# A change to a kernel

A Trainium2 kernel in raw Bass. Each change is traced through the code before it is run; then its result is given, and at the end why.

## The inputs

From the reference program:

~~~python
D_MODEL = 1024
BATCH = 1
SEQ = 256
DEPTH = 1
POOL_WINDOWS = (2, 4, 8, 16)
POOL_WIDTH = D_MODEL // 2
POOL_GROUP = POOL_WIDTH // len(POOL_WINDOWS)
HEAD_DIM = 64
N_HEADS = (D_MODEL // 2) // HEAD_DIM
N_KV_HEADS = 2
ATTN_WIDTH = N_HEADS * HEAD_DIM
KV_WIDTH = N_KV_HEADS * HEAD_DIM
WINDOW = 128
BLOCK = 128
ROPE_THETA = 500000.0
ROT_DIM = HEAD_DIM // 4
MIX_WIDTH = POOL_WIDTH + ATTN_WIDTH
IN_WIDTH = POOL_WIDTH + ATTN_WIDTH + 2 * KV_WIDTH
D_FF = 2816
EPS = 1e-6
NEG_INF = -1e30
CHUNK = 64
Q_BLOCK = 128
N_MEM = 256
SSD_HEADS = 16
SSD_HEAD_DIM = 64
SSD_D_INNER = SSD_HEADS * SSD_HEAD_DIM
SSD_GROUPS = 4
SSD_STATE = 128
SSD_CONV = 4
SSD_XBC = SSD_D_INNER + 2 * SSD_GROUPS * SSD_STATE
MLA_HEADS = 16
MLA_Q_RANK = 384
MLA_KV_RANK = 256
MLA_NOPE = 64
MLA_ROPE = 32
MLA_V = 64
ROPE_THETA_2 = 10000.0
MIX_WIDTH_2 = SSD_D_INNER + MLA_HEADS * MLA_V
IN_SSD = SSD_D_INNER + SSD_XBC + SSD_HEADS
IN_MLA = MLA_Q_RANK + MLA_KV_RANK + MLA_ROPE
MEM_HEADS = 4
def setup_inputs(seed=0):
    out = dict(first_inputs(seed))
    for name, value in second_inputs(seed + 1).items():
        if name != "x":
            out[name + "_2"] = value
    return out
def setup_inputs(seed=0):
    import zlib
    import numpy as np
    out = dict(_drawn_inputs(seed))
    spreads = {}
    factors = {'sinks': 5.391,
     'ffn2_post': 3.181,
     'norm_mix_w_2': 4.384,
     'ssd_conv_b_2': 8.0,
     'ssd_norm_w_2': 6.729,
     'mla_q_norm_w_2': 8.0,
     'mla_kv_norm_w_2': 8.0,
     'norm_memx_w_2': 8.0,
     'norm_mem_w_2': 8.0,
     'norm_ffn_w_2': 6.183,
     'ffn_conv_b_2': 26.319,
     'norm_final_w_2': 22.069,
     'ssd_d_2': 24.293}
    for name, (base, spread) in spreads.items():
        noise = np.random.default_rng([zlib.crc32(name.encode()), seed]).standard_normal(out[name].shape)
        drawn = base * np.exp(spread * noise) if base else spread * noise
        out[name] = __import__('jax').numpy.asarray(drawn.astype(out[name].dtype))
    for name, factor in factors.items():
        out[name] = (out[name] * factor).astype(out[name].dtype)
    return out
~~~

## The kernel

This version passes the check below. Parts that the changes do not touch are left out, as marked.

~~~python
from contextlib import ExitStack
import numpy as np
import concourse.bass as bass
from concourse import mybir
F32 = mybir.dt.float32
F32R = mybir.dt.float32r
BF16 = mybir.dt.bfloat16
I32 = mybir.dt.int32
ACT = mybir.ActivationFunctionType
ALU = mybir.AluOpType
AX = mybir.AxisListType
P = 128
TT = 2
S = TT * P
D = 1024
# ... lines 16 to 21 left out
HEADS, HD = 8, 64
THETA1, ROT1 = 500000.0, 16
SH, SP_, SG, SN = 16, 64, 4, 128
THETA2, ROT2 = 10000.0, 32
MH, NOPE, ROPE, MV = 16, 64, 32, 64
QK = NOPE + ROPE
# ... lines 28 to 37 left out
LAYERS = [("f0", 3 * NCH), ("win", 5), ("wout", 4), ("f1", 3 * NCH), ("in2", 15), ("qup", 3),
          ("kvup", 2), ("out_ssd", 4), ("out_mla", 4), ("mk", 4), ("mv", 4), ("mq", 4), ("mo", 4),
          ("f2", 3 * NCH)]
U0, _n = {}, 0
for _name, _k in LAYERS:
    U0[_name] = _n
# ... lines 44 to 62 left out
WINDOWS = [(0, (0, 1, 2, 3)), (0, (4, 5, 6, 7)), (1, (0, 1)), (1, (2, 3)), (1, (4, 5)), (1, (6, 7))]
# ... lines 64 to 81 left out
def col(name):
    if name == "ffn1_pre":
        return COL_F0
    t, r, _ = ROWS[name]
# ... lines 86 to 92 stand in the diff
    c[:, C_ID:C_ID + P] = np.eye(P)
    c[:, C_TRI:C_TRI + P] = i[:, None] <= i[None, :]
    c[:, C_GT:C_GT + P] = i[:, None] > i[None, :]
    t = np.arange(S)
    for g, w in enumerate(POOL_WINDOWS):
        m = ((t[:, None] <= t[None, :]) & (t[:, None] > t[None, :] - w)) / np.minimum(t + 1, w)[None, :]
        m = m - np.eye(S)
        at = C_BAND + g * 384
        c[:, at:at + S] = m[:P]
        c[:, at + S:at + 384] = m[P:, P:]
    c[:, C_MASK:C_MASK + P] = np.where(i[None, :] > i[:, None], 0.0, NEG)
    c[:, C_MASK + P:C_MASK + 2 * P] = np.where(i[None, :] <= i[:, None], 0.0, NEG)
# ... lines 105 to 110 stand in the diff
        q[t, :, t * P:t * P + 64] = 1.0
        k[t, :, t * P + 64:(t + 1) * P] = NEG
    return c, np.stack([q, k]).reshape(2, 2, MH * S)
def two_blocks(nc, a, consts, mla_rows, out):
    with ExitStack() as ctx:
        def sb(name, shape, dt=F32):
            return ctx.enter_context(nc.sbuf_tensor(name, shape, dt))
        def sem(name):
            return ctx.enter_context(nc.semaphore(name))
# ... lines 120 to 131 left out
        cst = sb("cst", [P, C_N])
        cols = sb("cols", [P, NCOLS + KT])
        rows_f0 = sb("rows_f0", [KT, P])
        ident_bf = sb("ident_bf", [P, P], BF16)
        mask_bf = sb("mask_bf", [P, 2 * P], BF16)
# ... lines 137 to 146 left out
        NA = TT * NFREQ
        ang = sb("ang", [P, 2, TT, NFREQ])
        turns = sb("turns", [P, 2, TT, NFREQ])
        trig = sb("trig", [P, 2, TT, NFREQ])
# ... lines 151 to 154 left out
        head_rows = sb("head_rows", [P, 3, SH])
# ... lines 156 to 161 left out
        sm = sb("sm", [P, 12, TT * SH])
        (mx3, neg3, sum3, rec3) = (sb(n, [P, MEMH * TT]) for n in ("mx3", "neg3", "sum3", "rec3"))
        with ExitStack() as under_arena:
            under_arena.enter_context(nc.sbuf_tensor("below_spare", [P, 10592], F32))
# ... lines 166 to 171 stand in the diff
            if len(dims) == 2:
                return v.rearrange("p (a b) -> p a b", a=dims[0])
            if len(dims) == 3:
                return v.rearrange("p (a b c) -> p a b c", a=dims[0], b=dims[1])
            return v
# ... lines 177 to 188 left out
        probT1 = [view(at, 512) for at in (7936, 9728)]
        w_pool_sb = view(8704, 4, P)
        pool_scale = view(9216, 512)
        zg = view(0, TT, D)
        tail = view(2048, TT, TAILW)
        xbcT = view(3424, 16, S)
        xbc_in = [view(7520 + i * 1024, TT, 512) for i in range(2)]
# ... lines 196 to 205 stand in the diff
        o2 = view(7520, TT, D)
        k_tok = view(9568, TT, MH, QK)
        v_tok = view(12640, TT, MH * MV)
        kT2 = view(14688, MH, S)
# ... lines 210 to 219 left out
        ps = ctx.enter_context(nc.psum_tensor("ps", [P, 8, 512], F32))
        dn = ps[:, 4:8, :].rearrange("p (t h) n -> p t (h n)", t=TT)
        y_banks = ps[:, 6:8, :].rearrange("p b n -> p (b n)")
        sums_of = lambda name: ssq_mla if name == "mla" else ssq
        factors_of = lambda name: rstd_mla if name == "mla" else rstd
        def banks(b, n):
            return ps[:, b:b + n, :].rearrange("p b n -> p (b n)")
# ... lines 227 to 232 stand in the diff
        def bh(ap, n):
            return ap.unsqueeze(1).broadcast_to([ap.shape[0], n] + list(ap.shape[1:]))
        weights_in = [sem(f"weights_in{i}") for i in range(RING)]
        (rounded, resid, unit_used) = map(sem, ("rounded", "resid", "unit_used"))
        x_in = [sem(f"x_in{t}") for t in range(TT)]
        (small_in, pos_in, ident_in, rows_in, gain_in, mem_in, mask_rows_in, out_written) = map(sem, (
            "small_in", "pos_in", "ident_in", "rows_in", "gain_in", "mem_in", "mask_rows_in", "out_written"))
        (cols_ps, cols_ready, consts_bf, half_ready, exp_warm) = map(sem, (
            "cols_ps", "cols_ready", "consts_bf", "half_ready", "exp_warm"))
        (ang_ready, trig_ready) = map(sem, ("ang_ready", "trig_ready"))
        (ssq_done, rstd_done, scaled, xt_ps, xt_hi, xt_lo) = map(sem, (
            "ssq_done", "rstd_done", "scaled", "xt_ps", "xt_hi", "xt_lo"))
        (gu_ps, silu_done, s_ready, hT_ps, hT_hi_done, hT_lo_done) = map(sem, (
            "gu_ps", "silu_done", "s_ready", "hT_ps", "hT_hi_done", "hT_lo_done"))
        (end_hT_ps, end_hT_hi, end_hT_lo, half_done) = map(sem, (
            "end_hT_ps", "end_hT_hi", "end_hT_lo", "half_done"))
        (first_rounded, first_resid) = map(sem, ("first_rounded", "first_resid"))
        (u_ready, uT_ps, taps_ready, tap2, tap1, tap0, conv_silu, conv_s) = map(sem, (
            "u_ready", "uT_ps", "taps_ready", "tap2", "tap1", "tap0", "conv_silu", "conv_s"))
        (post_ssq_done, post_sum_done, post_rstd_done, post_t, x_half, x_ready) = map(sem, (
            "post_ssq_done", "post_sum_done", "post_rstd_done", "post_t", "x_half", "x_ready"))
        (z1_act, z1_dve, pool_half, dT_ps, dT_ready, pool_ps, pool_ready) = map(sem, (
            "z1_act", "z1_dve", "pool_half", "dT_ps", "dT_ready", "pool_ps", "pool_ready"))
        (rope1_done, qT1_ps, kT1_ps, qT1_ready, kT1_ready) = map(sem, (
            "rope1_done", "qT1_ps", "kT1_ps", "qT1_ready", "kT1_ready"))
        (sc1_ps, neg1_ready, p1_ready, arg1_ready, sexp1_ready, pT1_ps, pT1_act, pT1_dve, o1_ps, o1_ready) = map(sem, (
            "sc1_ps", "neg1_ready", "p1_ready", "arg1_ready", "sexp1_ready", "pT1_ps", "pT1_act", "pT1_dve", "o1_ps",
            "o1_ready"))
        (wa_factor0, wa_scaled0) = map(sem, ("wa_factor0", "wa_scaled0"))
        (sc_ps, negm_ready, p_ready, pT_ps, pT_ready, o_ps, o_ready) = map(sem, (
# ... lines 263 to 268 stand in the diff
            "off_read", "side_added", "y0_read", "zs_ready", "skip_added"))
        (xs_ps, xs_tok_ready, xdt_ready, skip_ready, xd_end_ready, steps_ready, dm_ps, dm_exp, dm_masked, y_ps,
         off_ps, y_ready) = map(sem, ("xs_ps", "xs_tok_ready", "xdt_ready", "skip_ready", "xd_end_ready",
                                      "steps_ready", "dm_ps", "dm_exp", "dm_masked", "y_ps", "off_ps", "y_ready"))
        (q2_act, q2_dve, kv_ps, kv_act, kv_dve, k_rope_done, k_rope_spread, rope2_done, mT_ps, mT_act,
         mT_dve) = map(sem, ("q2_act", "q2_dve", "kv_ps", "kv_act", "kv_dve", "k_rope_done",
                             "k_rope_spread", "rope2_done", "mT_ps", "mT_act", "mT_dve"))
        (m_act, m_dve, m3_act, m3_dve) = map(sem, ("m_act", "m_dve", "m3_act", "m3_dve"))
        pT3_act = sem("pT3_act")
        (q3_ready, sc3_ps, neg3_ready, p3_ready, pT3_ps, pT3_ready, o3_ps, o3_ready, o3T_ps, o3_hi, o3_lo) = map(sem, (
            "q3_ready", "sc3_ps", "neg3_ready", "p3_ready", "pT3_ps", "pT3_ready", "o3_ps", "o3_ready", "o3T_ps",
            "o3_hi", "o3_lo"))
        (act_step, dve_step, pool_step) = map(sem, ("act_step", "dve_step", "pool_step"))
# ... lines 282 to 303 left out
        def heads_of(w, v):
            t, heads = WINDOWS[w]
            return v[:, t * HEADS + heads[0]:t * HEADS + heads[-1] + 1]
# ... lines 307 to 311 left out
        POST_SCALE = {"f0": 2.0, "wout": 1.0, "f1": 2.0, "final": 1.0}
# ... lines 313 to 322 left out
        def width(u):
            if u == U0["in2"] + 10:
                return 8 * (IN2 - 3584)
            if U0["qup"] <= u < U0["kvup"]:
# ... lines 327 to 338 left out
        block = ctx.enter_context(nc.Block())
# ... lines 340 to 421 left out
        def _(act):
# ... lines 423 to 427 left out
            act.dma_start(cst[:, 0:P], consts[:, 0:P]).then_inc(ident_in, 16)
            act.dma_start(rows_f0[:, :], a["ffn1_pre"][0].rearrange("(r n) -> r n", n=P)).then_inc(ident_in, 16)
            def split(k, c=0):
                if isinstance(c, int) and k + 3 * c >= UNITS:
                    return
                n = width(k) if isinstance(c, int) else UW
                act.wait_ge(weights_in[k % RING], 32 * c + 32 * (k // RING + 1))
                if HOME_BEFORE[k] is not None:
                    act.wait_ge(unit_used, 3 * c + (HOME_BEFORE[k] + 1))
                act.activation(w_hi[HOME[k]][:, 0:n], raw[k % RING][:, 0:n], ACT.Copy).then_inc(rounded, 1)
# ... lines 438 to 441 left out
            def squares(name, tiles=range(TT)):
                parts = dict(NORMS)[name]
                if parts:
                    for i, src in enumerate(mem_parts[name]):
                        n, at = parts[i], COL0.get(name, 0) + sum(parts[:i])
# ... lines 447 to 462 left out
            def turned(name, first, n):
                parts = dict(NORMS)[name]
                for k in range(first, first + n):
                    act.wait_ge(xt_ps, kts(name, min(k // 2 * 2 + 2, kt_of(name))))
                    src = ps[:, TURN_BANK[name] + k // 2, k % 2 * S:k % 2 * S + S]
                    if parts:
                        g = col(GAIN[name]) + k
                        act.activation(xT_hi[:, SLOT0.get(name, 0) + k, :], src, ACT.Copy,
                                       scale=cols[:, g:g + 1]).then_inc(xt_hi, 1)
# ... lines 472 to 476 left out
            def turned_tile(name, t):
                for k in range(KT):
# ... lines 479 to 481 left out
                    act.activation(xT_hi[:, k, t * P:t * P + P], turn_at(name, t, k), ACT.Copy,
                                   scale=cols[:, g:g + 1]).then_inc(xt_hi, 1)
# ... lines 484 to 487 left out
            def post(name):
                i = POST.index(name)
                src = X if name == "final" else dn
                for t in range(TT):
                    if name == "final":
                        act.wait_ge(x_ready, 2 * len(XU) - 1 + t)
                    if name != "final":
                        for h in range(2):
# ... lines 496 to 498 left out
                            act.activation(junk[:, 512 * h:512 * h + 512], ps[:, 4 + 2 * t + h, :], ACT.Square,
                                           scale=POST_SCALE[name] * float(D) ** -0.5,
# ... lines 501 to 508 left out
            def chunk(f, conv, k, c, peeled):
# ... lines 510 to 531 left out
                if conv:
# ... lines 533 to 535 left out
                    for q in range(4):
                        act.activation(conv_y[:, q, :], ps[:, 2 + q // 2, q % 2 * S:q % 2 * S + S], ACT.Identity,
                                       bias=conv_now[:, 6 + q // 2, q % 2:q % 2 + 1],
                                       scale=conv_now[:, 4 + q // 2, q % 2:q % 2 + 1]).then_inc(tap2, 1)
# ... lines 540 to 554 left out
            def feed_forward(f, conv):
# ... lines 556 to 575 left out
                if f == 0:
                    act.wait_ge(cols_ps, 2)
                    act.activation(cols[:, 0:NCOLS], ps[:, 3, 0:NCOLS], ACT.Copy).then_inc(cols_ready, 1)
# ... lines 579 to 585 left out
            def exps(gi):
                kind, g, nk, hg, dv = GROUPS[gi]
                scale = QK ** -0.5
                at = 0
# ... lines 590 to 613 left out
            def z1_tile0(c, w, bank):
# ... lines 615 to 618 left out
                act.activation(dst, src, ACT.Copy, scale=rstd[:, 0, 0:1]).then_inc(z1_act, 1)
            def window_exps(w):
# ... lines 621 to 623 left out
                t, heads = WINDOWS[w]
# ... lines 625 to 630 left out
            def window_pT(w):
# ... lines 632 to 634 left out
                act.activation(probT1[w % 2][:, :], ps[:, 2 + w % 2, :], ACT.Copy).then_inc(pT1_act, 1)
            def sink_exps(t):
                act.wait_ge(arg1_ready, 2 if t == 0 else 6)
                c = t * HEADS
                act.activation(sexp1[:, c:c + HEADS], arg1[:, c:c + HEADS], ACT.Exp).then_inc(sexp1_ready, 1)
# ... lines 640 to 642 left out
            def wa_turned(t):
                act.wait_ge(xt_ps, kts("wa", 4 * t + 4))
                for k in range(4):
                    g = col("g_attn") + k
                    act.activation(xT_hi[:, k, t * P:t * P + P], wa_at(t, k), ACT.Copy,
                                   scale=cols[:, g:g + 1]).then_inc(xt_hi, 1)
# ... lines 649 to 657 left out
            act.activation(qT1[:, :, :].rearrange("p a b -> p (a b)"), banks(6, 2), ACT.Copy).then_inc(qT1_ready, 1)
            act.activation(rec1[:, 0:1], neg_half[:, 0:1], ACT.Exp).then_inc(exp_warm, 1)
# ... lines 660 to 678 left out
            act.activation(dT[:, :, :].rearrange("p a b -> p (a b)"), banks(0, 2), ACT.Copy).then_inc(dT_ready, 1)
# ... lines 680 to 694 left out
            for n in range(5):
# ... lines 696 to 699 left out
                if n < 4:
                    if n >= 2:
                        act.wait_ge(xbT_ps, n - 1)
                    act.activation(xbc_in[n % 2][:, 0, :], ps[:, b, :], ACT.Copy,
                                   scale=rstd[:, 0, 0:1]).then_inc(in2_act, 1)
                else:
                    act.activation(tail[:, 0, 0:512], ps[:, b, :], ACT.Copy,
                                   scale=rstd[:, 0, 0:1]).then_inc(in2_act, 1)
                if n >= 1:
# ... lines 709 to 712 left out
                    for q in range(4):
                        ft = 4 * m + q
                        act.activation(conv_x[:, q, :], ps[:, 4 + m % 2 * 2 + q // 2, q % 2 * S:q % 2 * S + S],
                                       ACT.Identity, bias=cols[:, col("ssd_conv_b_2") + ft:col("ssd_conv_b_2") + ft + 1],
                                       scale=cols[:, col("ssd_conv_w_2") + 48 + ft:col("ssd_conv_w_2") + 49 + ft])\
# ... lines 718 to 723 left out
            act.activation(tail[:, 0, 512:TAILW], ps[:, IN2_BANKS[5], 0:TAILW - 512], ACT.Copy,
                           scale=rstd[:, 0, 0:1]).then_inc(in2_act, 1)
# ... lines 726 to 728 left out
            act.activation(sm[:, 2, :], sm[:, 1, :], ACT.Exp)
            act.activation(sm[:, 3, 0:SH], head_rows[:, 1, :], ACT.Exp).then_inc(dt_exp, 1)
            act.wait_ge(xs_ps, 1)
            for t in range(TT):
                act.activation(xs_tok[:, t, :], dn[:, t, :], ACT.Copy).then_inc(xs_tok_ready, 1)
            split(u + 14)
            def z_out(n):
                c, b = IN2_CHUNKS[n], IN2_BANKS[n]
                act.wait_ge(unit_used, in2_unit0(n) + 2)
                for t in range(TT):
                    last = act.activation(zg[:, t, 512 * c:512 * c + 512], ps[:, b + t, :], ACT.Copy,
                                          scale=rstd[:, t, 0:1])
                last.then_inc(in2_act, 1)
            def decay_exp(i):
                act.wait_ge(dm_ps, i + 1)
                if i >= 2:
# ... lines 745 to 762 stand in the diff
            turned("mla", 0, 5)
            split(U0["qup"] + 2)
            for t in range(TT):
                act.activation(zg[:, t, :], zg[:, t, :], ACT.Silu).then_inc(zs_ready, 1)
            rstd_is("mla")
            for i in range(3):
# ... lines 769 to 772 left out
                act.wait_ge(unit_used, U0["qup"] + i + 1)
                act.activation(q_tok[:, 0, :, :].rearrange("p a b -> p (a b)")[:, 512 * i:512 * i + 512],
                               ps[:, 2 * i, :], ACT.Copy, scale=rstd_mla[:, 0, 0:1]).then_inc(q2_act, 1)
                if i < 2:
                    split(U0["kvup"] + i)
            for s in range(4):
# ... lines 779 to 785 left out
                act.activation(k_tok[:, 0, 4 * s:4 * s + 4, 0:NOPE], kv[:, :, 0:NOPE], ACT.Copy, scale=rstd_mla[:, 0, 1:2])
                act.activation(v_tok[:, 0, 256 * s:256 * s + 256].rearrange("p (h n) -> p h n", h=4), kv[:, :, NOPE:],
                               ACT.Copy, scale=rstd_mla[:, 0, 1:2]).then_inc(kv_act, 1)
            for j in range(0, 16, 2):
                act.wait_ge(mT_ps, j + 1)
                dst = kT2 if j < 8 else qT2
                act.activation(dst[0:QK, 2 * (j % 8):2 * (j % 8) + 2, :],
                               ps[0:QK, MT_BANK[j % 4], :].rearrange("p (a b) -> p a b", a=2), ACT.Copy).then_inc(mT_act, 1)
# ... lines 794 to 796 left out
            act.activation(prob_T(3)[:, 1024:1536], ps[:, 5, :], ACT.Copy).then_inc(pT3_act, 1)
# ... lines 798 to 804 left out
            act.activation(kT3[:, 0:4, :].rearrange("p a b -> p (a b)"), banks(0, 2), ACT.Copy).then_inc(m3_act, 1)
# ... lines 806 to 809 left out
            act.activation(v3[:, 0, :], dn[:, 0, :], ACT.Copy).then_inc(m_act, 1)
            def mem_q(h):
                act.wait_ge(unit_used, U0["mq"] + h + 1)
                act.activation(qT3[:, 2 * h:2 * h + 2, :].rearrange("p a b -> p (a b)"), ps[:, MEM_Q_BANK[h], :],
                               ACT.Copy).then_inc(q3_ready, 1)
            def mem_exps(h):
# ... lines 816 to 818 left out
                for t in range(TT):
                    c = h * TT + t
                    last = act.activation(prob3[h % 2][:, t * S:t * S + S], ps[:, 2, t * S:t * S + S], ACT.Exp,
                                          bias=neg3[:, c:c + 1], scale=MEMD ** -0.5, accum_out=sum3[:, c:c + 1])
                last.then_inc(p3_ready, 1)
            def mem_out_hi(h):
# ... lines 825 to 827 left out
                act.activation(xT_hi[:, 2 * h:2 * h + 2, :].rearrange("p a b -> p (a b)"), ps[:, 1, :],
                               ACT.Copy).then_inc(o3_hi, 1)
# ... lines 830 to 853 left out
        def _(pool):
# ... lines 855 to 863 left out
            def norm(name):
                n = len(dict(NORMS)[name])
                pool.wait_ge(ssq_done, parts_done(name))
                at = PART0.get(name, 0)
                rs = factors_of(name)[:, :, at:at + n]
                link(nc.gpsimd.tensor_scalar(rs, sums_of(name)[:, :, at:at + n], EPS, None, ALU.add))
# ... lines 870 to 884 left out
            pool.dma_start(cst[:, P:C_N], consts[:, P:C_N]).then_inc(small_in, 16)
# ... lines 886 to 908 left out
                nc.gpsimd.tensor_tensor(rstd[:, t, 0:1], rstd[:, t, 0:1], neg_half[:, 0:1],
                                        ALU.pow).then_inc(rstd_done if t else wa_factor0, 1)
            norm("wp")
            post("wout")
# ... lines 913 to 926 stand in the diff
                nc.gpsimd.tensor_tensor(v, v, bc(head_rows[:, 2, :], SP_), ALU.mult).then_inc(skip_ready, 1)
            for i in range(4):
                step_rows(i)
            pool.wait_ge(xdt_ready, 1)
            pool.wait_ge(cum_exp, 1)
            nc.gpsimd.tensor_tensor(xd_end[:, :].rearrange("p (h n) -> p h n", h=SH),
# ... lines 933 to 940 stand in the diff
            pool.wait_ge(k_rope_done, 1)
            for t in range(TT):
                nc.gpsimd.tensor_copy(k_tok[:, t, :, NOPE:QK], bh(k_rope[:, t, :], MH)).then_inc(k_rope_spread, 1)
            pool.wait_ge(q2_act, 3)
            pool.wait_ge(q2_dve, 3)
            n1, n2 = ROT1 // 2, ROT2 // 2
            both = lambda i: trig[:, i, :, n1:NFREQ].unsqueeze(2).broadcast_to([P, TT, MH, n2])
# ... lines 948 to 953 left out
            TTp(h1, t4[0], t4[1], ALU.subtract)
# ... lines 955 to 973 left out
        def _(dve):
# ... lines 975 to 979 left out
            TTn = nc.vector.tensor_tensor
# ... lines 981 to 983 left out
            def split(k, c=0):
                if isinstance(c, int) and k + 3 * c >= UNITS:
                    return
                n = width(k) if isinstance(c, int) else UW
                dve.wait_ge(rounded, 3 * c + (k + 1))
                TTn(w_lo[HOME[k]][:, 0:n], raw[k % RING][:, 0:n], w_hi[HOME[k]][:, 0:n].bitcast(F32),
                    ALU.subtract).then_inc(resid, 1)
            def split_first():
                dve.wait_ge(first_rounded, 1)
                TTn(w_lo[0][:, 0:UW // 2], raw[0][:, 0:UW // 2], w_hi[0][:, 0:UW // 2].bitcast(F32),
                    ALU.subtract).then_inc(first_resid, 1)
                dve.wait_ge(rounded, 1)
                TTn(w_lo[0][:, UW // 2:UW], raw[0][:, UW // 2:UW], w_hi[0][:, UW // 2:UW].bitcast(F32),
                    ALU.subtract).then_inc(resid, 1)
            def rstd_is(name):
                dve.wait_ge(rstd_done, REAL.index(name) + 1)
            def scaled_input(name):
                parts = dict(NORMS)[name]
                if name in SCALE_FIRST:
                    rstd_is(name)
                    at = COL0.get(name, 0)
                    for i, src in enumerate(mem_parts[name]):
                        for t in range(TT):
                            c = PART0.get(name, 0) + i
                            last = nc.vector.tensor_scalar(xs[:, t, at:at + parts[i]], src[:, t, :], rstd[:, t, c:c + 1],
                                                           None, ALU.mult)
                        at += parts[i]
                    last.then_inc(scaled, 1)
            def turned(name, first, n):
                parts = dict(NORMS)[name]
                for k in range(first, first + n):
# ... lines 1015 to 1018 left out
                    if parts:
                        g = col(GAIN[name]) + k
                        STT(out=xT_lo[:, slot, :], in0=src, scalar=cols[:, g:g + 1], in1=hi, op0=ALU.mult,
                            op1=ALU.subtract).then_inc(xt_lo, 1)
                    else:
                        TTn(xT_lo[:, k, :], src, hi, ALU.subtract).then_inc(xt_lo, 1)
# ... lines 1025 to 1027 left out
            def turned_tile(name, t, first=0, n=KT):
                for k in range(first, first + n):
# ... lines 1030 to 1032 left out
                    STT(out=xT_lo[:, k, t * P:t * P + P], in0=turn_at(name, t, k), scalar=cols[:, g:g + 1],
                        in1=xT_hi[:, k, t * P:t * P + P].bitcast(F32), op0=ALU.mult, op1=ALU.subtract).then_inc(xt_lo, 1)
            def times_gain(name, t):
                i = POST.index(name)
                for h in range(2):
# ... lines 1038 to 1043 left out
                    TTn(xs[:, t, c], ps[:, 4 + 2 * t + h, :], gain_row[:, c], ALU.mult).then_inc(post_t, 1)
# ... lines 1045 to 1061 left out
            def add_to_x(name):
                dve.wait_ge(unit_used, END[name])
                for t in range(TT):
                    TTn(X[:, t, :], dn[:, t, :], X[:, t, :], ALU.add).then_inc(x_ready, 1)
            def add_tile(name, t):
                for h in range(2):
                    half_is_done(dve, name, t, h)
                    c = slice(512 * h, 512 * h + 512)
                    TTn(X[:, t, c], dn[:, t, c], X[:, t, c], ALU.add).then_inc(x_ready if h else x_half, 1)
            def chunk(f, conv, k, c, peeled):
# ... lines 1072 to 1089 left out
                if conv:
# ... lines 1091 to 1100 left out
                    TTn(act_s[:, :, :], silu_g[:, :, :], conv_y[:, 2:4, :], ALU.mult).then_inc(conv_s, 1)
                    dve.wait_ge(hT_hi_done, j + (hT_n(fc) + 1))
                    TTn(hT_lo[:, :, :], act_s[:, :, :], hT_hi[:, :, :].bitcast(F32), ALU.subtract).then_inc(hT_lo_done, 1)
# ... lines 1104 to 1165 left out
            def row_max(gi):
                kind, g, nk, hg, dv = GROUPS[gi]
                scale = QK ** -0.5
                at, b = 0, gi % 2
# ... lines 1170 to 1196 left out
            def side_add(i):
                dve.wait_ge(unit_used, U0["out_ssd"] + i + 1)
                c = slice(256 * i, 256 * i + 256)
                if i < 3:
                    TTn(X[:, :, c], ps[:, 7, :].rearrange("p (t n) -> p t n", t=TT), X[:, :, c], ALU.add).then_inc(side_added, 1)
                else:
                    for t in range(TT):
                        TTn(X[:, t, c], ps[:, 7, t * 256:t * 256 + 256], X[:, t, c], ALU.add).then_inc(x_ready, 1)
# ... lines 1205 to 1222 left out
            def window_max(w):
                dve.wait_ge(sc1_ps, w + 1)
                t, heads = WINDOWS[w]
                link(nc.vector.tensor_reduce(heads_of(w, mx1), ps[:, w % 2, :].rearrange("p (h n) -> p h n", h=len(heads)),
                                             AX.X, ALU.max))
                STT(out=heads_of(w, neg1), in0=heads_of(w, mx1), scalar=-HD ** -0.5,
                    in1=neg_sinks[:, heads[0]:heads[-1] + 1], op0=ALU.mult, op1=ALU.min).then_inc(neg1_ready, 1)
                dve.wait_ge(neg1_ready, w + 1)
                TTn(heads_of(w, arg1), sink_row[:, heads[0]:heads[-1] + 1], heads_of(w, neg1), ALU.add).then_inc(arg1_ready, 1)
# ... lines 1232 to 1236 left out
            def window_out(t):
# ... lines 1238 to 1244 left out
                TTn(o1[:, t, :].rearrange("p (h n) -> p h n", h=HEADS), ps[:, 6 + t, :].rearrange("p (h n) -> p h n", h=HEADS),
                    bc(rec1[:, c], HD), ALU.mult).then_inc(o1_ready, 1)
# ... lines 1247 to 1254 left out
            def wa_turned(t):
                for k in range(4):
                    dve.wait_ge(xt_hi, kts("wa", 4 * t + 4))
                    g = col("g_attn") + k
                    STT(out=xT_lo[:, k, t * P:t * P + P], in0=wa_at(t, k), scalar=cols[:, g:g + 1],
                        in1=xT_hi[:, k, t * P:t * P + P].bitcast(F32), op0=ALU.mult, op1=ALU.subtract).then_inc(xt_lo, 1)
# ... lines 1261 to 1296 left out
            for t in range(TT):
                TTn(pool_y[:, t, :], ps[:, t, :], pool_scale[:, :], ALU.mult).then_inc(pool_ready, 1)
# ... lines 1299 to 1306 left out
            def dt_and_x():
                row = lambda i: sm[:, i, :]
                rowt = lambda i: sm[:, i, :].rearrange("p (t h) -> p t h", t=TT)
                dve.wait_ge(in2_act, 5)
                dve.wait_ge(in2_dve, 5)
                link(TTn(rowt(0), tail[:, :, 0:SH], bh(head_rows[:, 0, :], TT), ALU.add))
                link(nc.vector.tensor_scalar(row(1), row(0), -1.0, None, ALU.mult))
                TTn(row(1), row(1), row(0), ALU.min).then_inc(dt_arg, 1)
# ... lines 1315 to 1319 left out
                link(TTn(row(4), row(4), row(2), ALU.mult))
                link(TTn(row(5), row(4), row(4), ALU.mult))
                link(nc.vector.tensor_scalar(row(9), row(5), 1 / 17, None, ALU.mult))
                for d in (15, 13, 11, 9, 7, 5, 3):
                    link(STT(out=row(9), in0=row(9), scalar=1 / d, in1=row(5), op0=ALU.add, op1=ALU.mult))
                link(STT(out=row(9), in0=row(9), scalar=1.0, in1=row(4), op0=ALU.add, op1=ALU.mult))
                link(STT(out=row(10), in0=row(9), scalar=2.0, in1=row(6), op0=ALU.mult, op1=ALU.add))
# ... lines 1327 to 1333 stand in the diff
            def masked_cb():
                for i, g in enumerate(CB_ORDER):
                    dve.wait_ge(cb_ps, i + 1)
                    TTn(cbm[:, g, 0:2 * P].rearrange("p (a b) -> p a b", a=2), ps[:, g, 0:2 * P].rearrange("p (a b) -> p a b", a=2),
                        bh(tri, 2), ALU.mult)
# ... lines 1339 to 1373 left out
            def decay_mask(i):
                t, g = i // SG, i % SG
                dve.wait_ge(dm_exp, i + 1)
                TTn(decay[i % 2][:, :, :], decay[i % 2][:, :, :], bh(cbm[:, g, t * P:t * P + P], 4),
                    ALU.mult).then_inc(dm_masked, 1)
            dve.wait_ge(cbm_ready, SG)
            decay_mask(0)
            decay_mask(1)
            split(U0["qup"])
            decay_mask(2)
            decay_mask(3)
            split(U0["qup"] + 1)
            decay_mask(4)
            dve.wait_ge(y_ps, SG)
            dve.wait_ge(skip_ready, 1)
            TTn(y_ssd[:, 0, :], y_banks[:, :], xs_tok[:, 0, :], ALU.add).then_inc(y0_read, 1)
            decay_mask(5)
            dve.wait_ge(off_ps, 1)
            dve.wait_ge(cum_exp, 1)
            TTn(y_ssd[:, 1, :].rearrange("p (h n) -> p h n", h=SH),
                banks(2, 2).rearrange("p (h n) -> p h n", h=SH),
                bc(sm[:, 8, SH:2 * SH], SP_), ALU.mult).then_inc(off_read, 1)
            dve.wait_ge(off_read, 1)
            dve.wait_ge(skip_ready, 2)
            TTn(y_ssd[:, 1, :], y_ssd[:, 1, :], xs_tok[:, 1, :], ALU.add).then_inc(skip_added, 1)
# ... lines 1399 to 1401 left out
            split(U0["qup"] + 2)
            dve.wait_ge(y_ps, 2 * SG)
            dve.wait_ge(skip_added, 1)
            link(TTn(y_ssd[:, 1, :], y_banks[:, :], y_ssd[:, 1, :], ALU.add))
            dve.wait_ge(y0_read, 1)
            for t in range(TT):
                dve.wait_ge(zs_ready, t + 1)
                TTn(y_ssd[:, t, :], y_ssd[:, t, :], zg[:, t, :], ALU.mult).then_inc(y_ready, 1)
# ... lines 1410 to 1416 left out
            for i in range(3):
                if i:
                    split(U0["qup"] + i + 2)
                dve.wait_ge(unit_used, U0["qup"] + i + 1)
# ... lines 1421 to 1482 left out
            def mem_out(h):
# ... lines 1484 to 1487 left out
                TTn(o3[:, :, h * MEMD:h * MEMD + MEMD], ps[:, 0, :].rearrange("p (t n) -> p t n", t=TT),
                    bc(rec3[:, c], MEMD), ALU.mult).then_inc(o3_ready, 1)
            def mem_out_lo(h):
                dve.wait_ge(o3_hi, h + 1)
                TTn(xT_lo[:, 2 * h:2 * h + 2, :].rearrange("p a b -> p (a b)"), ps[:, 1, :],
                    xT_hi[:, 2 * h:2 * h + 2, :].rearrange("p a b -> p (a b)").bitcast(F32),
                    ALU.subtract).then_inc(o3_lo, 1)
# ... lines 1495 to 1536 left out
        def _(pe):
# ... lines 1538 to 1753 left out
            def scores(gi):
# ... lines 1755 to 1757 left out
                at = 0
# ... lines 1759 to 1818 left out
            def window_scores(w):
                if w >= 2:
                    pe.wait_ge(p1_ready, w - 1)
                t, heads = WINDOWS[w]
# ... lines 1823 to 1825 left out
                for i, h in enumerate(heads):
                    at = h // 4 * HD
# ... lines 1828 to 1837 left out
            def window_weighted(w):
                pT1_is(pe, w)
                t, heads = WINDOWS[w]
                for i, h in enumerate(heads):
                    for kt in range(t + 1):
                        at = (i * (t + 1) + kt) * P
# ... lines 1844 to 1902 left out
            for g in range(4):
                at = C_BAND + 384 * g
                out_ = ps[:, g // 2, g % 2 * S:g % 2 * S + S]
                pe.matmul(out_, z1[:, 0, g * P:g * P + P], cst[:, at:at + S], start=True, stop=True)
                last = pe.matmul(out_[:, P:S], z1[:, 1, g * P:g * P + P], cst[:, at + S:at + S + P], start=False, stop=True,
# ... lines 1908 to 1948 left out
            def z_part(n, half, t, rs):
                k = in2_unit0(n) + half
                pe.wait_ge(resid, k + 1)
                for r in rs:
                    last = product(ps[:, IN2_BANKS[n] + t, :], xT(4 * half + r, t), wt(k, 512 * r, 512),
                                   half == 0 and r == 0, half == 1 and r == 3)
                if t == 1 and r == 3:
                    last.then_inc(unit_used, 1)
            def z1_piece(i):
                z_part(7, i // 4, i // 2 % 2, (0, 1) if i % 2 == 0 else (2, 3))
            pe.wait_ge(in2_act, 5)
            pe.wait_ge(in2_dve, 5)
            for t in range(TT):
                z_part(6, 0, t, range(4))
            pe.wait_ge(xbc_ready, 4)
            for t in range(TT):
# ... lines 1965 to 1977 stand in the diff
                last.then_inc(cb_ps, 1)
            pe.wait_ge(xs_tok_ready, 2)
# ... lines 1980 to 1996 stand in the diff
                if i == SG:
                    pe.wait_ge(y0_read, 1)
                for h in range(4):
                    at = (4 * g + h) * SP_
                    last = pe.matmul(y_banks[:, at:at + SP_], decay[i % 2][:, h, :], xdt[:, t, at:at + SP_],
                                     start=True, stop=True)
                last.then_inc(y_ps, 1)
            def state_out():
                pe.wait_ge(xd_end_ready, 1)
                pe.wait_ge(cum_exp, 1)
                for g_ in range(SG):
# ... lines 2008 to 2029 left out
            pe.wait_ge(dm_exp, 2 * SG)
            xT_there("mla", 4)
            for i in range(3):
                narrow(U0["qup"] + i, 2 * i, 3, 0, 512, 512).then_inc(unit_used, 1)
# ... lines 2034 to 2136 left out
            def mem_weighted(h):
# ... lines 2138 to 2143 left out
                for t in range(TT):
                    for kt in range(TT):
                        at = (t * TT + kt) * P
# ... lines 2147 to 2206 left out
~~~

## The check

Each version is built for the chip and then run in the instruction-level simulator with its race detector on. The run must end, and the outputs must be finite and agree with the reference within bounds. A version can fail by a data race, a semaphore race, a deadlock, NaN or inf, wrong values, a read of memory that it has not written, or a refusal by the build. The simulator fills memory that was never written with NaN and refuses most reads of bytes that still belong to an earlier tile.

## Change 1, to the kernel above

~~~diff
--- before.py
+++ after.py
@@ -86,7 +86,8 @@
     return COL_AT[t] + r
 C_ID, C_TRI, C_GT, C_BAND, C_MASK, C_FREQ = 0, 128, 256, 384, 384 + 4 * 384, 384 + 4 * 384 + 256
 NFREQ = ROT1 // 2 + ROT2 // 2
-C_N = C_FREQ + NFREQ
+C_HEAD = C_FREQ + NFREQ
+C_N = C_HEAD + SH
 def constants():
     c = np.zeros((P, C_N), np.float32)
     i = np.arange(P)
@@ -105,6 +106,7 @@
     f1 = THETA1 ** (-np.arange(0, ROT1, 2) / ROT1)
     f2 = 1.0 / (THETA2 ** (np.arange(0, ROT2, 2) / ROT2))
     c[:, C_FREQ:C_FREQ + NFREQ] = np.concatenate([f1, f2])[None, :]
+    c[:, C_HEAD:C_N] = i[:, None] % 32 == np.arange(SH)[None, :]
     q = np.zeros((2, MH, S), np.float32)
     k = np.zeros((2, MH, S), np.float32)
     for t in range(TT):
@@ -166,6 +168,14 @@
             for i in range(2):
                 w_hi.append(under_arena.enter_context(nc.sbuf_tensor(f"spare_hi{i}", [P, UW], F32R)))
                 w_lo.append(under_arena.enter_context(nc.sbuf_tensor(f"spare_lo{i}", [P, UW], F32R)))
+        with ExitStack() as under_arena:
+            under_arena.enter_context(nc.sbuf_tensor("below_cum", [P, 11616], F32))
+            cum_rhs = under_arena.enter_context(nc.sbuf_tensor("cum_rhs", [P, SH, P], F32R))
+            under_arena.enter_context(nc.sbuf_tensor("below_cumT", [P, 2816], F32))
+            cumT_hi = under_arena.enter_context(nc.sbuf_tensor("cumT_hi", [P, TT, P], F32R))
+            under_arena.enter_context(nc.sbuf_tensor("below_cum_r", [P, 1536], F32))
+            cum_r = under_arena.enter_context(nc.sbuf_tensor("cum_r", [P, TT, P], F32R))
+            cum_l = under_arena.enter_context(nc.sbuf_tensor("cum_l", [P, TT, P], F32R))
         arena = sb("arena", [P, 18784])
         def view(at, *dims):
             v = arena[:, at:at + int(np.prod(dims))]
@@ -196,10 +206,10 @@
         xs_tok = view(7520, TT, D)
         conv_x = view(9568, 4, S)
         xdt = view(9568, TT, D)
-        steps = view(11616, SH, P)
         decay = [view(13664 + i * 512, 4, P) for i in range(2)]
         cbm = view(14688, SG, 3 * P)
         y_ssd = view(16224, TT, D)
+        adt_cols = view(16224, TT, 4, 32)
         qT2 = view(0, MH, S)
         rope_tmp = [view(7520 + 512 * i, TT, MH, ROT2 // 2) for i in range(4)]
         q_tok = view(4448, TT, MH, QK)
@@ -227,6 +237,7 @@
         ident = cst[:, C_ID:C_ID + P]
         tri = cst[:, C_TRI:C_TRI + P]
         later = cst[:, C_GT:C_GT + P]
+        heads = cst[:, C_HEAD:C_HEAD + SH]
         ident_n = lambda n: cst[0:n, C_ID:C_ID + n]
         def bc(ap, n):
             return ap.unsqueeze(ap.ndim).broadcast_to(list(ap.shape) + [n])
@@ -263,6 +274,8 @@
             "sc_ps", "negm_ready", "p_ready", "pT_ps", "pT_ready", "o_ps", "o_ready"))
         (in2_act, in2_dve, xbT_ps, conv_first, conv_tap, xbc_ready) = map(sem, (
             "in2_act", "in2_dve", "xbT_ps", "conv_first", "conv_tap", "xbc_ready"))
+        (cum_ones, cumT_ready, cumT_act, cumT_dve, steps_act) = map(sem, (
+            "cum_ones", "cumT_ready", "cumT_act", "cumT_dve", "steps_act"))
         (dt_arg, dt_exp, adt_ready, dt_ready, cum_ps, cum_exp, cb_ps, cbm_ready) = map(sem, (
             "dt_arg", "dt_exp", "adt_ready", "dt_ready", "cum_ps", "cum_exp", "cb_ps", "cbm_ready"))
         (off_read, side_added, y0_read, zs_ready, skip_added) = map(sem, (
@@ -745,18 +758,37 @@
                     act.wait_ge(y_ps, i - 1)
                 act.activation(decay[i % 2][:, :, :].rearrange("p a b -> p (a b)"), ps[:, i % 2, :],
                                ACT.Exp).then_inc(dm_exp, 1)
+            def step_rows(i):
+                g = i % SG
+                for h in range(4 * g, 4 * g + 4):
+                    last = act.activation(cum_rhs[:, h, :], cum_r[:, i // SG, :].bitcast(F32), ACT.Copy,
+                                          scale=heads[:, h:h + 1])
+                last.then_inc(steps_act, 1)
+            act.wait_ge(cum_ps, 1)
+            act.activation(cumT_hi[:, :, :], ps[:, 3, 0:S].rearrange("p (a b) -> p a b", a=TT),
+                           ACT.Copy).then_inc(cumT_ready, 1)
+            act.activation(sm[:, 8, :], ps[:, 3, S:S + 2 * SH], ACT.Exp).then_inc(cum_exp, 1)
+            z_out(6)
+            act.wait_ge(cumT_ready, 1)
+            act.wait_ge(cum_ones, 3)
+            act.activation(cum_r[0:32, :, :], cumT_hi[0:32, :, :].bitcast(F32), ACT.Copy).then_inc(cumT_act, 1)
+            act.activation(cum_l[64:96, :, :], cumT_hi[64:96, :, :].bitcast(F32), ACT.Copy).then_inc(cumT_act, 1)
+            split(U0["qup"])
             act.wait_ge(in2_dve, 6)
             squares("mla")
-            z_out(6)
-            split(U0["qup"])
-            act.wait_ge(cum_ps, 1)
-            act.activation(sm[:, 8, :], ps[:, 3, 384:416], ACT.Exp).then_inc(cum_exp, 1)
+            act.wait_ge(cumT_act, 2)
+            act.wait_ge(cumT_dve, 2)
             decay_exp(0)
+            step_rows(4)
             decay_exp(1)
+            step_rows(5)
             decay_exp(2)
+            step_rows(6)
             split(U0["qup"] + 1)
-            for i in range(3, 6):
-                decay_exp(i)
+            decay_exp(3)
+            step_rows(7)
+            decay_exp(4)
+            decay_exp(5)
             z_out(7)
             decay_exp(6)
             decay_exp(7)
@@ -913,14 +945,17 @@
             norm("f1")
             post("f1")
             norm("in2")
-            pool.wait_ge(adt_ready, 1)
-            adt = sm[:, 7, :].rearrange("p (t h) -> p t h", t=TT)
+            nc.gpsimd.memset(adt_cols[:, :, :, :], 0.0).then_inc(cum_ones, 1)
+            pool.wait_ge(cum_ones, 1)
+            nc.gpsimd.memset(cum_r[64:128, :, :].bitcast(F32), 1.0).then_inc(cum_ones, 1)
+            pool.wait_ge(cum_ones, 2)
+            nc.gpsimd.memset(cum_l[0:64, :, :].bitcast(F32), 1.0).then_inc(cum_ones, 1)
+            pool.wait_ge(cumT_act, 2)
+            pool.wait_ge(cumT_dve, 2)
             def step_rows(i):
-                if i >= 4:
-                    pool.wait_ge(dm_ps, i - 3)
                 t, g = i // SG, i % SG
-                nc.gpsimd.tensor_tensor(steps[:, 4 * g:4 * g + 4, :], bh(tri, 4), bc(adt[:, t, 4 * g:4 * g + 4], P),
-                                        ALU.mult).then_inc(steps_ready, 1)
+                nc.gpsimd.tensor_tensor(cum_rhs[:, 4 * g:4 * g + 4, :], bh(cum_r[:, t, :].bitcast(F32), 4),
+                                        bc(heads[:, 4 * g:4 * g + 4], P), ALU.mult).then_inc(steps_ready, 1)
             def skip(t):
                 pool.wait_ge(xs_tok_ready, t + 1)
                 v = xs_tok[:, t, :].rearrange("p (h n) -> p h n", h=SH)
@@ -933,8 +968,6 @@
                                     xdt[:, 0, :].rearrange("p (h n) -> p h n", h=SH),
                                     bc(sm[:, 8, 0:SH], SP_), ALU.mult).then_inc(xd_end_ready, 1)
             skip(0)
-            for i in range(4, 8):
-                step_rows(i)
             skip(1)
             norm("mla")
             norm("out_ssd")
@@ -1327,7 +1360,20 @@
                 dtv = rowt(10)
                 STT(out=rowt(7), in0=dtv, scalar=-1.0, in1=bh(sm[:, 3, 0:SH], TT), op0=ALU.mult,
                     op1=ALU.mult).then_inc(adt_ready, 1)
+                dve.wait_ge(adt_ready, 1)
+                dve.wait_ge(cum_ones, 1)
+                for b, sign in ((0, 1.0), (2, -1.0)):
+                    for i in range(2):
+                        nc.vector.tensor_scalar(adt_cols[:, :, b + i, 0:SH], rowt(7), sign, None,
+                                                ALU.mult).then_inc(adt_ready, 1)
                 for t in range(TT):
+                    if t:
+                        dve.wait_ge(cumT_ready, 1)
+                        dve.wait_ge(cum_ones, 3)
+                        dve.wait_ge(cum_exp, 1)
+                        for at, to in ((32, cum_r), (96, cum_l)):
+                            TTn(to[at:at + 32, :, :], ps[at:at + 32, 3, 0:S].rearrange("p (a b) -> p a b", a=TT),
+                                cumT_hi[at:at + 32, :, :].bitcast(F32), ALU.subtract).then_inc(cumT_dve, 1)
                     dve.wait_ge(xs_tok_ready, t + 1)
                     TTn(xdt[:, t, :].rearrange("p (h n) -> p h n", h=SH), dn[:, t, :].rearrange("p (h n) -> p h n", h=SH),
                         bc(dtv[:, t, :], SP_), ALU.mult).then_inc(xdt_ready, 1)
@@ -1965,13 +2011,23 @@
                 for ft in range(8):
                     last = pe.transpose(dn[:, t, ft * P:ft * P + P], xbcT[:, ft, t * P:t * P + P], ident)
             last.then_inc(xs_ps, 1)
-            for t in range(TT):
-                z_part(6, 1, t, range(4))
+            z_part(6, 1, 0, range(4))
+            z_part(6, 1, 1, range(2))
             pe.wait_ge(in2_act, 6)
             pe.wait_ge(in2_dve, 6)
+            pe.wait_ge(adt_ready, 5)
+            for t in range(TT):
+                pe.matmul(ps[:, 3, t * P:t * P + P], adt_cols[:, t, :, :].rearrange("p a b -> p (a b)"), tri,
+                          start=True, stop=True)
+            pe.matmul(ps[:, 3, S:S + SH], later, sm[:, 7, 0:SH], start=True, stop=True)
+            pe.matmul(ps[:, 3, S + SH:S + 2 * SH], tri, sm[:, 7, SH:2 * SH], start=True, stop=True).then_inc(cum_ps, 1)
+            z_part(6, 1, 1, range(2, 4))
             for g in CB_ORDER:
                 if g == 0:
                     pe.wait_ge(in2_act, 7)
+                if g == 3:
+                    pe.wait_ge(cum_exp, 1)
+                    pe.wait_ge(cumT_dve, 2)
                 for i, (s_, l_) in enumerate(((0, 0), (1, 1), (0, 1))):
                     last = pe.matmul(ps[:, g, i * P:i * P + P], xbcT[:, 8 + g, s_ * P:s_ * P + P],
                                      xbcT[:, 12 + g, l_ * P:l_ * P + P], start=True, stop=True)
@@ -1980,17 +2036,17 @@
             pe.wait_ge(xdt_ready, 2)
             z1_piece(0)
             z1_piece(1)
-            pe.wait_ge(adt_ready, 1)
+            pe.wait_ge(cumT_act, 2)
+            pe.wait_ge(cumT_dve, 2)
             pe.wait_ge(cbm_ready, 4)
-            pe.matmul(ps[:, 3, 384:400], later, sm[:, 7, 0:SH], start=True, stop=True)
-            pe.matmul(ps[:, 3, 400:416], tri, sm[:, 7, SH:2 * SH], start=True, stop=True).then_inc(cum_ps, 1)
             def decay_sums(i):
                 t, g = i // SG, i % SG
-                pe.wait_ge(steps_ready, i + 1)
+                pe.wait_ge(steps_act if t else steps_ready, g + 1)
                 if i >= 2:
                     pe.wait_ge(dm_exp, i - 1)
-                pe.matmul(ps[:, i % 2, :], later, steps[:, 4 * g:4 * g + 4, :].rearrange("p a b -> p (a b)"),
-                          start=True, stop=True).then_inc(dm_ps, 1)
+                pe.matmul(ps[:, i % 2, :], mask_bf[:, P:2 * P], bh(ident_bf[:, :], 4), start=True, stop=False)
+                pe.matmul(ps[:, i % 2, :], cum_l[:, t, :], cum_rhs[:, 4 * g:4 * g + 4, :].rearrange("p a b -> p (a b)"),
+                          start=False, stop=True).then_inc(dm_ps, 1)
             def decay_out(i):
                 t, g = i // SG, i % SG
                 pe.wait_ge(dm_masked, i + 1)
~~~

### Trace

1. Diff, in order.
 - `C_HEAD`, `C_N`: 16 more constant columns, one-hot in `i % 32`.
 - Second `under_arena`: `cum_rhs` at words 11616–13664, `cumT_hi` 16480–16736, `cum_r` 18272–18528, `cum_l` 18528–18784.
 - View `steps` goes; `adt_cols` arrives at 16224–16480; name `heads`.
 - Semaphores `cum_ones`, `cumT_ready`, `cumT_act`, `cumT_dve`, `steps_act`.
 - Scalar queue: `cumT_hi`, `cum_exp` earlier, two row copies, `step_rows(4..7)`.
 - Pool: three memsets; `step_rows` only for 0..3, other inputs.
 - Vector: four `adt_cols` writes, two residual subtractions.
 - PE: cum matmuls to bank 3 columns 0:288, moved up; `z_part(6, 1, 1)` split; waits at g == 3; two-matmul `decay_sums`.

2. Layout. 11616 + 16·128 = 13664; + 2816 = 16480; + 256 = 16736; + 1536 = 18272; + 256 + 256 = 18784, the arena's length. `xdt` ends at 11616, `decay` spans 13664–14688, `cbm` 14688–16224. The one overlap inside the phase is `y_ssd` (16224–18272) over `adt_cols` and `cumT_hi`. `y_ssd[:, 0, :]` is written after `dve.wait_ge(y_ps, SG)`; those PE products follow PE's waits for `cumT_act` and `cumT_dve`, hence the last `cumT_hi` reads, and follow the `adt_cols` reads. Closed. Permanent growth is 64 bytes a partition; the total cannot be formed.

3. Older owners of 16224–18784. `UW` looks like 2048 (`512 * r` for four r), so the spare weight slots span 10592–18784. The memsets follow `norm("in2")` and carry no `unit_used` wait. Could an in2 weight unit still live there? `HOME` and `HOME_BEFORE` are left out. f1's products precede the in2 squares through X; in2's own homes are unseen. This stays open and cannot be called a fault.

4. Arithmetic. `adt_cols` has four blocks of 32 columns, heads in 0:16, signs +, +, -, -; zeros elsewhere from the memset (`dve.wait_ge(cum_ones, 1)`). With `tri`, rows 0–63 of bank 3 hold +cum twice, rows 64–127 hold -cum twice. `cum_r` is hi, lo, 1, 1; `cum_l` is 1, 1, -hi, -lo. The head column keeps rows h, 32+h, 64+h, 96+h, so the product is cum[l] - cum[m]. For m > l that is positive, and the exponential could overflow; the preceding matmul gives mask[l, P+m], which is NEG exactly when m > l, by `np.where(i[None, :] <= i[:, None], 0.0, NEG)`. The old sum had the same value for m <= l, and `tri` in `cbm` zeroes the rest. Values agree, with hi plus lo limiting the rounding loss.

5. Unwritten bytes? `cum_r`: 0–31 Scalar, 32–63 Vector, 64–127 memset. `cum_l`: 0–63 memset, 64–95 Scalar, 96–127 Vector. All 128 rows are covered for both t, so no NaN meets a zero of `heads`. The Pool waits for `cumT_act` 2 and `cumT_dve` 2 before reading; both lie behind `cum_ones` 3.

6. Bank 3. PE writes it after `in2_act` 6 and `in2_dve` 6, the waits already guarding the first CB products. Four `start=True` groups share it but none continues after another starts; the Trainium skill's PSUM page states that the flag clears bits, not data, so earlier columns stand. Scalar reads 0:256 then 256:288; Vector waits for `cumT_ready` and `cum_exp` before reading, which keeps the two readers off one bank. CB g=3 overwrites 0:384 after `cum_exp` 1 and `cumT_dve` 2. The Vector waits carry `cumT_ready` along. No collision.

7. `cum_rhs` reuse. Pool writes groups 0..3, `steps_ready` 1..4. `decay_sums(0)` waits 1. `step_rows(4)` overwrites group 0 after `decay_exp(0)`, which waits `dm_ps` 1; `step_rows(5)` after `dm_ps` 2; `step_rows(7)` after `dm_ps` 4. `decay_sums(4)` waits `steps_act` 1, `decay_sums(7)` waits 4. The removed Pool wait on `dm_ps` is replaced by these. Closed.

8. Cycles? Scalar waits `cum_ps` before `z_out(6)`. PE raises `cum_ps` after `adt_ready` 5 (1 + 4 increments), `in2_act` 6 and two pieces of unit 12. The Vector part up to `adt_ready` 5 needs `dt_exp` and `cum_ones` 1, both earlier in their queues. PE then finishes z_part(6,1,1), raising `unit_used`, so `z_out(6)` proceeds. g=3 needs `cum_exp` and `cumT_dve`, all before `z_out(6)` on Scalar.

9. Is `masked_cb` possibly called before `dt_and_x`? Then `cb_ps` 4 would need `cumT_dve` from behind it. In the old code g == 0 already waited `in2_act` 7, and Scalar's dt exponentials, which need `dt_arg`, stand before `z_out(6)`; that order would have hung already. It is therefore `dt_and_x` first. Whether Vector's split of unit 12 precedes `dt_and_x` is in left-out lines: `cumT_ready` now depends on it through `z_part(6, 1, 0, ...)`. Open, though Scalar's matching split stands before `split(u + 14)`.

10. Later splits. `split(U0["qup"])` moved behind the `cumT_act` increments, so PE's decay stage does not wait on it. `squares("mla")` only feeds `norm("mla")`, after `skip(1)`. No cycle.

11. Legality. Subtractions read one PSUM operand, and all operands start at 32 or 96 alike. Pool touches only SBUF. The bf16 and F32R matmuls form one group in bank i%2, first with `start=True`; nothing else opens there between. `cum_l[0:64]` is filled through `.bitcast(F32)` and then read as F32R; 1.0 needs no rounding, and the Trainium skill does not say a build check objects. Nested functions that assign `heads` do so locally; no printed line rebinds the outer name.

12. Semaphores: each new one has one incrementing engine, and its thresholds are reached only by ordered increments (Pool waits between memsets; pairs are waited at their total).

13. Later owners: Scalar's and Vector's copies into `kT2` (14688–18784) come after `mT_ps`, behind all decay products and so behind `steps_act`; `k_tok` over `cum_rhs` likewise follows PE's mla work.

14. Forecast: a pass. The riskiest printed access is `step_rows(4)` overwriting `cum_rhs` group 0, closed by `decay_exp(0)`'s `act.wait_ge(dm_ps, i + 1)`. What remains is unseen: the spare slots under the early memsets (a race) and the place of unit 12's split (a hang).

Verdict before the run: it passes the check (chance of passing: 68 in 100).

### Result

The version passed the check. It also gave the right result on a Trainium2 chip.

## Why change 1 passed

A near version failed with a data race:

~~~text
PsumBankConflict: PSUM bank conflict (core 0): DVE READ(ps) and the earlier Activation READ(ps) both use PSUM bank 3, partitions 32-63, and nothing orders them: the earlier instruction is Activation instruction #324 and engine DVE is only synchronized with Activation instructions through #323.
Prior Instruction I-969 : ACT Activation out=[dt.float32@sm_set+256:[[384, 128], [1, 32]]] in=[dt.float32@ps_set+1792:[[4096, 128], [1, 32]], 0, 1, 0] func=ActivationFunctionType.Exp  update:S[cum_exp]++1
[cut]
~~~

From that version to this one:

~~~diff
--- before.py
+++ after.py
@@ -1371,4 +1371,5 @@
                         dve.wait_ge(cumT_ready, 1)
                         dve.wait_ge(cum_ones, 3)
+                        dve.wait_ge(cum_exp, 1)
                         for at, to in ((32, cum_r), (96, cum_l)):
                             TTn(to[at:at + 32, :, :], ps[at:at + 32, 3, 0:S].rearrange("p (a b) -> p a b", a=TT),
~~~

Bank 3 is where the change could most easily have broken. PE writes the running sums to columns 0:288. Scalar reads columns 0:256 into `cumT_hi`, raising `cumT_ready`, then reads 256:288 for `sm[:, 8, :]`, raising `cum_exp`. Vector then reads columns 0:256 at partitions 32–63 and 96–127 for the residuals.

`dve.wait_ge(cumT_ready, 1)` covers only the first Scalar read; the exponential comes after it on the same queue. The near version lacked `dve.wait_ge(cum_exp, 1)`, the only line that differs. The message names exactly that pair: a Vector read against Activation instruction #324, the Exp that updates `cum_exp`, with Vector synchronized only through #323.

The deciding rule, in the message and on the Trainium skill's PSUM page, is that unordered accesses by two engines to one bank and 32-partition quadrant conflict. The page includes reads against reads and disjoint columns. The added wait orders the Vector reads after both Scalar reads.

On the PE side, `pe.wait_ge(cum_exp, 1)` and `pe.wait_ge(cumT_dve, 2)` at `g == 3` hold the overwrite of columns 0:384 until all three sets of reads are done. Dropping those waits was not run.

The trace in hindsight. The forecast was right. Step 6 decided it: it paired the Vector subtraction with both Scalar reads of bank 3 and named `cum_exp` as the closing wait. Step 8 is false where it puts `cumT_dve` "all before `z_out(6)` on Scalar": Vector raises `cumT_dve`, in `dt_and_x`; only its Scalar prerequisites, `cumT_ready` and `cum_exp`, come before `z_out(6)`. Step 10 is false where it says that PE's decay stage does not wait on `split(U0["qup"])`: `decay_sums(i)` waits for `dm_exp` from i = 2 and for `steps_act` from i = 4, and Scalar raises both behind that split, so only the first two sums are free of it.

Steps 3 and 9 left the spare weight slots and the place of unit 12's split to unprinted lines. The pass with the race detector shows neither a race nor a hang there in the simulator, and the chip gave the right result.

To carry over. When a change makes a second engine read a PSUM bank, list every access to that bank by the first engine, reads and other columns included, and check that the wait covers the last of them rather than only the one that produces the needed data.
